# A change to a kernel

A Trainium2 kernel in raw Bass. Each change is traced through the code before it is run; then its result is given, and at the end why.

## The inputs

From the reference program:

~~~python
D_MODEL = 1024
BATCH = 1
SEQ = 512
DEPTH = 1
SSM_WIDTH = 512
SSM_GROUP = 16
SSM_GROUPS = SSM_WIDTH // SSM_GROUP
SSM_STATE = 64
DT_MIN = 0.001
DT_MAX = 0.1
N_HEADS = 8
N_KV_HEADS = 2
HEAD_DIM = 64
Q_PER_KV = N_HEADS // N_KV_HEADS
ATTN_WIDTH = N_HEADS * HEAD_DIM
KV_WIDTH = N_KV_HEADS * HEAD_DIM
WINDOW = 128
BLOCK = 128
SPLITS = (SSM_WIDTH,
          SSM_WIDTH + ATTN_WIDTH,
          SSM_WIDTH + ATTN_WIDTH + KV_WIDTH,
          SSM_WIDTH + ATTN_WIDTH + 2 * KV_WIDTH,
          SSM_WIDTH + ATTN_WIDTH + 2 * KV_WIDTH + D_MODEL)
IN_COLS = SSM_WIDTH + ATTN_WIDTH + 2 * KV_WIDTH + 2 * D_MODEL
N_GROUPS = 4
EXPERTS_PER_GROUP = 4
N_EXPERTS = N_GROUPS * EXPERTS_PER_GROUP
TOP_K = 2
D_EXPERT = 256
EPS = 1e-6
NEG = -1e30
kernel_name = "hybrid_s5_swa_sink_hmoe"
~~~

The reference program's inputs, by name, type and shape:

~~~text
x: float32 [1, 512, 1024]
norm_mix: float32 [1, 1024]
w_in: float32 [1, 1024, 3328]
ssm_lam_re: float32 [1, 32, 64]
ssm_lam_im: float32 [1, 32, 64]
ssm_log_dt: float32 [1, 32]
ssm_b_re: float32 [1, 32, 64, 16]
ssm_b_im: float32 [1, 32, 64, 16]
ssm_c_re: float32 [1, 32, 16, 64]
ssm_c_im: float32 [1, 32, 16, 64]
ssm_d: float32 [1, 512]
w_ssm_glu_val: float32 [1, 512, 1024]
w_ssm_glu_gate: float32 [1, 512, 1024]
q_norm: float32 [1, 64]
k_norm: float32 [1, 64]
attn_sinks: float32 [1, 8]
w_attn_up: float32 [1, 512, 1024]
w_out: float32 [1, 1024, 1024]
norm_ffn: float32 [1, 1024]
w_coarse: float32 [1, 1024, 4]
w_fine: float32 [1, 1024, 16]
w_expert_up: float32 [1, 16, 1024, 512]
w_expert_down: float32 [1, 16, 256, 1024]
~~~

## The kernel

This version passes the check below. Parts that the changes do not touch are left out, as marked.

~~~python
import math
from contextlib import ExitStack
import concourse.bass as bass
from concourse import mybir
F32 = mybir.dt.float32
F32R = mybir.dt.float32r
I32 = mybir.dt.int32
U32 = mybir.dt.uint32
ALU = mybir.AluOpType
ACT = mybir.ActivationFunctionType
AX_X = mybir.AxisListType.X
P = 128
# ... lines 13 to 19 left out
def hybrid_layer(nc, x, norm_mix, w_in, lam_re, lam_im, log_dt, b_re, b_im, c_re, c_im, d_skip,
                 w_glu_val, w_glu_gate, q_norm, k_norm, sinks, w_attn_up, w_out, norm_ffn,
                 w_coarse, w_fine, w_up, w_down, out):
    SEQ, D = x.shape[1], x.shape[2]
    DC = D // P
    TT = SEQ // P
# ... lines 26 to 29 left out
    ST = GROUPS * STATE // P
    SPC = ST // CT_
    SUB = 4
    CH = SEQ // SUB
    TCH = 2 * GCH
    HEADS, HD = sinks.shape[1], q_norm.shape[1]
    KVH = 2
    QPK = HEADS // KVH
    AW = HEADS * HD
    KW = KVH * HD
# ... lines 40 to 51 left out
    h2_rows = nc.dram_tensor("h2_rows", [SEQ, D], F32, kind="Internal").ap()
    out_rows = out[0]
    with ExitStack() as ctx:
        def sb(name, shape, dt=F32):
            return ctx.enter_context(nc.sbuf_tensor(name, shape, dt))
        def sem(name):
            return ctx.enter_context(nc.semaphore(name))
        SLOT = DC * 512
        DOWN = 2 * D
        SSM_FLOATS = 2 * 512 + 2 * 512 + 2 * SPC * (SUB + 1) * TCH + 512 + 2 * 512 + 2 * 512 + 2 * 512 + 6 * 512
        PIECE = DC * 256
        sizes = dict(raw=2 * PIECE, pair=4 * PIECE, ht=2 * SLOT, uz=CT_ * 512, qy=4 * 512, gs=SLOT, ga=SLOT, u4=ST * CH,
                     att=3 * 1024, v=TT * KW, kt=KVH * SEQ, rot=4 * SPC * CH // 2, ssm=max(SSM_FLOATS, 4 * DOWN + 6 * 256))
        arena_at = (nc.sbuf_base + 31) // 32 * 32
        front = ("raw", "pair", "ht")
# ... lines 67 to 72 left out
        def part(name, start, size, /, **dims):
            o = at[name] + start
            v = arenas[0][:, o:o + size] if name in front else arenas[1][:, o - n_front:o - n_front + size]
            if dims:
                v = v.rearrange("row (%s) -> row %s" % (" ".join(dims), " ".join(dims)),
                                **{k: d for k, d in list(dims.items())[1:]})
            return v
        def rounded(name, where, start, shape):
            return nc.alloc_sbuf_tensor_at(name, shape, F32R, offset=arena_at + 4 * (at[where] + start))
        raw = [part("raw", s * PIECE, PIECE) for s in range(2)]
        places = [("pair", 0), ("pair", 2 * PIECE), ("ht", 0), ("ht", 2 * PIECE)]
        split = rounded("split", "pair", 0, [P, 2, 2, 2, PIECE])
        q_split = rounded("q_split", "gs", 0, [P, 2, 2, PIECE])
        o_split = rounded("o_split", "ssm", 0, [P, 2, 2, PIECE])
        w_high = [split[:, s // 2, s % 2, 0] for s in range(4)] + [w[:, s, 0] for w in (q_split, o_split) for s in range(2)]
        w_low = [split[:, s // 2, s % 2, 1] for s in range(4)] + [w[:, s, 1] for w in (q_split, o_split) for s in range(2)]
        out_halves = [[w[:, :, f] for f in range(2)] for w in (o_split, split[:, 1])]
        h_high = rounded("h_high", "ht", 0, [P, DC, SEQ])
        h_low = rounded("h_low", "ht", SLOT, [P, DC, SEQ])
        m_high = rounded("m_high", "gs", 0, [P, DC, SEQ])
        m_low = rounded("m_low", "ga", 0, [P, DC, SEQ])
        down = [part("ssm", s * DOWN, DOWN, k=2, n=D) for s in range(4)]
        HALF = SLOT // 2
        up_high = [rounded(f"up_high{s}", "gs", s * HALF, [P, HALF]) for s in range(3)]
        x_in = part("gs", 0, SLOT, t=TT, d=D)
        xn = part("ga", 0, SLOT, t=TT, d=D)
        mix_gain = part("qy", 0, D)
        ffn_gain = part("kt", 0, D)
        x2 = part("uz", 0, SLOT, t=TT, d=D)
        ts_gate = part("gs", 0, SLOT, m=DC, t=SEQ)
        ta_gate = part("ga", 0, SLOT, m=DC, t=SEQ)
        uT = part("uz", 0, CT_ * 512, c=CT_, j=SUB, n=CH)
        zT = part("uz", 0, CT_ * 512, c=CT_, t=SEQ)
        qT = part("qy", 0, 4 * 512, h=4, t=SEQ)
        u4 = part("u4", 0, ST * CH, s=ST, n=CH)
        qk_raw = [part("att", 512 * i, 512, h=HEADS, d=HD) for i in range(2)]
        qk_sq = [part("att", 1024 + 512 * i, 512, h=HEADS, d=HD) for i in range(2)]
        qk_nrm = [part("att", 2048 + 512 * i, 512, h=HEADS, d=HD) for i in range(2)]
        v_tok = part("v", 0, TT * KW, t=TT, n=KW)
        kT = part("kt", 0, KVH * SEQ, g=KVH, t=SEQ)
        probs = [part("att", 1024 * i, 1024, h=QPK, k=2 * P) for i in range(2)]
        pT = part("att", 2048, 1024, f=2, h=QPK, q=P)
        def R(i):
            return part("att", i * P, P)[0:ST, :]
        o = 0
        ssm = {}
        for name, n in [("Bre", 512), ("Bim", 512), ("Cre", 512), ("Cim", 512), ("CL", 2 * SPC * (SUB + 1) * TCH), ("toep", 512), ("Ec", 512), ("Es", 512),
                        ("w1T", 1024), ("w1", 1024)] + [(f"t{i}", 512) for i in range(4)] + [("Sre", 512), ("Sim", 512)]:
            ssm[name] = (o, n)
            o += n
        def spart(name, start=0, size=None, /, **dims):
            return part("ssm", ssm[name][0] + start, size or ssm[name][1], **dims)
        Bre, Bim = (spart(n, s=ST, c=TCH) for n in ("Bre", "Bim"))
        Cre, Cim = (spart(n, s=ST, c=TCH) for n in ("Cre", "Cim"))
        NCL = SPC * (SUB + 1) * TCH
        CLre, CLim = (spart("CL", f * NCL, NCL, s=SPC, j=SUB + 1, c=TCH) for f in range(2))
        toep = spart("toep", q=SPC, n=SUB * TCH)
        Ec, Es = spart("Ec", q=SPC, n=CH), spart("Es", q=SPC, n=CH)
        w1T = spart("w1T", f=2, q=SPC, n=P)
        w1 = spart("w1", f=2, q=SPC, i=SUB, c=TCH)
        tb = [spart(f"t{i}", q=SPC, n=CH) for i in range(4)]
        Sre, Sim = spart("Sre", q=SPC, n=CH), spart("Sim", q=SPC, n=CH)
        xg = [part("raw", D * i, D) for i in range(2)]
        xgT = [part("raw", 2 * D + D * i, D, k=DC, n=P) for i in range(2)]
# ... lines 137 to 144 stand in the diff
        dn_high = [rounded("dn_high", "att", 0, [P, D])] * (NE - 1) + [rounded("dn_high_last", "ga", 0, [P, D])]
        dn_low = [rounded(f"dn_low{s}", "ssm", s * DOWN, [P, D]) for s in range(4)]
        th_e = [part("ssm", 4 * DOWN + 256 * i, 256) for i in range(2)]
        a1_e = [part("ssm", 4 * DOWN + 512 + 256 * i, 256) for i in range(2)]
        act_e = [part("ssm", 4 * DOWN + 1024 + 256 * i, 256) for i in range(2)]
        pick = [rounded(f"pick{i}", "rot", 512 * i, [P, TT, CAP])[:] for i in range(2)]
        ident = sb("ident", [P, P])
        before = sb("before", [P, P], F32R)
        ones = sb("ones", [P, P], F32R)
        slot_no = sb("slot_no", [P, CAP])
        neg_dist = sb("neg_dist", [P, 2 * P], F32R)
        dist_raw = part("rot", 0, 2 * P)
        slope_eye = rounded("slope_eye", "ga", SLOT - HEADS * P, [P, HEADS, P])
        tok_id = sb("tok_id", [P, TT])
        par_i = sb("par_i", [P, 1], I32)
        par = sb("par", [P, 3])
        half_col = sb("half_col", [P, 16])
        halfpi = sb("halfpi", [P, 1])
        d_col = sb("d_col", [P, CT_])
        qg = sb("qg", [P, 3])
        sink = sb("sink", [P, HEADS])
        ssq = sb("ssq", [P, 3 * TT])
        gain_col = sb("gain_col", [P, DC])
        rstd = sb("rstd", [P, 2 * TT])
        qss = sb("qss", [P, 2 * TT, HEADS])
        qrs = sb("qrs", [P, 2 * TT, HEADS])
        ldt = sb("ldt", [ST, 2, 2])
        prm = sb("prm", [P, 7, ST])
        b_raw = spart("Sre", 0, 512, f=2, s=ST, h=GCH)
        c_raw = spart("Sim", 0, 512, f=2, c=CT_, p=STATE)
        c_exp = part("ga", 0, 1024, f=2, c=CT_, g=2, p=STATE)
        pw = sb("pw", [P, 2, SUB + 1, ST])
        pw_down = sb("pw_down", [P, 2, SUB - 1, ST])
        e1 = sb("e1", [P, 2, 3, ST])
        sc_t = sb("sc_t", [P, 6, ST])
        et = part("rot", 0, 4 * SPC * CH // 2, f=4, s=SPC, n=CH // 2)
        weight_tmp = sb("weight_tmp", [P, SPC, SUB * TCH])
        smx = sb("smx", [P, 2, 6, QPK])
        rw = sb("rw", [P, DC, NG + NE])
        GT = TT * (NG + 1)
        beats = part("att", 0, GT * EPG * EPG, g=GT, n=EPG * EPG)
        rank = part("att", 320, GT * EPG, t=TT, g=NG + 1, e=EPG)
        lg = part("att", 400, GT * EPG, g=GT, e=EPG)
        below = part("att", 480, GT * EPG, g=GT, e=EPG)
        kept = part("att", 560, TT * NE, t=TT, e=NE)
        top = part("att", 624, GT)
        best_group = part("att", 644, TT * NG, t=TT, g=NG)
        both_sums = part("att", 660, 4 * TT, f=4, t=TT)
        chosen = rounded("chosen", "att", 704, [P, TT, NE])
        tg = rounded("tg", "att", 1024, [P, NE, TT, 4])
        pos = sb("pos", [P, NE, TT])
        flag_f = sb("flag_f", [P, 1])
        flag = sb("flag", [1, 1], I32)
        idx_all = sb("idx_all", [P, NE], U32)
        idx_half = sb("idx_half", [P, 2, NE - HALVED], U32)
        gate_all = sb("gate_all", [P, NE])
        idx = sb("idx", [P, 2], U32)
        gate = sb("gate", [P, 1])
        def bank(name):
            return ctx.enter_context(nc.psum_tensor(name, [P, 512], F32))
        pj = [bank("pj0"), bank("pj1")]
        tp = [bank("tp0"), bank("tp1")]
        sc = [bank("sc0"), bank("sc1")]
        mb = [bank("m0"), bank("m1")]
        const_ready = sem("const_ready")
        small_loaded, rows_loaded = sem("small_loaded"), sem("rows_loaded")
        mix_gain_loaded, ffn_gain_loaded = sem("mix_gain_loaded"), sem("ffn_gain_loaded")
        x_loaded = [sem(f"x_loaded{t}") for t in range(TT)]
        x_again = sem("x_again")
        ring_loaded = [sem(f"ring_loaded{s}") for s in range(12)]
        raw_loaded = [sem("raw_loaded0"), sem("raw_loaded1")]
        high_done, low_done = sem("high_done"), sem("low_done")
        h_high_done = sem("h_high_done")
        zy_high, zy_low = sem("zy_high"), sem("zy_low")
        m_high_done, m_low_done = sem("m_high_done"), sem("m_low_done")
        down_loaded = [sem(f"down_loaded{s}") for s in range(4)]
        sq_done = sem("sq_done")
        var_done = sem("var_done")
        rstd_done = sem("rstd_done")
        xn_done = sem("xn_done")
        pj_full, tp_full = sem("pj_full"), sem("tp_full")
        pj_free = [sem("pj_free0"), sem("pj_free1")]
        tp_free = [sem("tp_free0"), sem("tp_free1")]
        uT_done, u4_loaded = sem("uT_done"), sem("u4_loaded")
        qk_evac, qk_var, qk_rstd, qk_norm = sem("qk_evac"), sem("qk_var"), sem("qk_rstd"), sem("qk_norm")
        v_done, qT_done = sem("v_done"), sem("qT_done")
        gates_done = sem("gates_done")
        sc_full, m_ready, exp_done, p_done = (sem(n) for n in ("sc_full", "m_ready", "exp_done", "p_done"))
        slopes_done = sem("slopes_done")
        sum_ready = sem("sum_ready")
        pT_done, av_done = sem("pT_done"), sem("av_done")
        prm_act, prm_dve = sem("prm_act"), sem("prm_dve")
        rows_done, cexp_done, bbd_done = (sem(n) for n in ("rows_done", "cexp_done", "bbd_done"))
        rot_done = sem("rot_done")
        e_done = sem("e_done")
        w1_done, w1T_done, cl_done, toep_done = (sem(n) for n in ("w1_done", "w1T_done", "cl_done", "toep_done"))
        bu_full, bu_read, S_done = sem("bu_full"), sem("bu_read"), sem("S_done")
        y_full, y_evac, z_full, yv_done = (sem(n) for n in ("y_full", "y_evac", "z_full", "yv_done"))
        z_sq, z_arg, z_th, z_done = (sem(n) for n in ("z_sq", "z_arg", "z_th", "z_done"))
        mg_full, mg_act, mg_free, merged_done = (sem(n) for n in ("mg_full", "mg_act", "mg_free", "merged_done"))
        x2_done = sem("x2_done")
        n2_done, h2_scaled, h2T_done, lg_full = (sem(n) for n in ("n2_done", "h2_scaled", "h2T_done", "lg_full"))
        h2_stored = [sem(f"h2_stored{t}") for t in range(TT)]
        r_dve, r_act, r_pe = sem("r_dve"), sem("r_act"), sem("r_pe")
        route_done, flag_done = sem("route_done"), sem("flag_done")
        dve_chain, pool_chain = sem("dve_chain"), sem("pool_chain")
        pick_done, idx_full, idx_done = (sem(n) for n in ("pick_done", "idx_full", "idx_done"))
        gathered = [sem("gathered0"), sem("gathered1")]
        x2_stored, y_added = sem("x2_stored"), sem("y_added")
        half_added = [sem("half_added0"), sem("half_added1")]
        xt_full, xt_done, th_done, act_done = (sem(n) for n in ("xt_full", "xt_done", "th_done", "act_done"))
        up_high_done, up_low_done = sem("up_high_done"), sem("up_low_done")
        xt_high_done = sem("xt_high_done")
        at_full, at_done, dn_full, y_scaled = (sem(n) for n in ("at_full", "at_done", "dn_full", "y_scaled"))
        o_pick, o_idxf, o_idx, o_gath, o_xt, o_xtd, o_up = (sem(n) for n in ("o_pick", "o_idxf", "o_idx", "o_gath", "o_xt", "o_xtd", "o_up"))
        o_th, o_act, o_at, o_atd, o_dn, o_y, o_st, o_w, o_pos = (sem(n) for n in ("o_th", "o_act", "o_at", "o_atd", "o_dn", "o_y", "o_st", "o_w", "o_pos"))
        gather_turn = sem("gather_turn")
        half_used = sem("half_used")
        first_idx, shares_done = sem("first_idx"), sem("shares_done")
        dn_high_done, dn_low_done, at_low_done = (sem(n) for n in ("dn_high_done", "dn_low_done", "at_low_done"))
        pj_order, tp_order = [], []
        for t in range(TT):
            tp_order += [("h", t, f) for f in range(2)]
        pj_order += [("u", c) for c in range(CT_)]
        tp_order += [("prm",), ("ct", 0), ("ct", 1)]
        for j in range(2 * TT):
            pj_order += [("qkv", j)]
            if j >= 2:
                tp_order += [("qkt", j - 2)]
        tp_order += [("qkt", j) for j in range(2 * TT - 2, 2 * TT)]
        for i in range(2 * DC + 1):
            if i < 2 * DC:
                pj_order += [("gate", i)]
            if i % 4 == 0 and i < 2 * DC:
                tp_order += [("w", i // 4, 0), ("w", i // 4, 1)]
            if i % 4 == 2:
                tp_order += [("k", i // 4)]
            if i % 2 == 1:
                tp_order += [("pt", i // 2, f) for f in range(2 if i // 2 >= KVH else 1)]
            if i % 2 == 0 and i >= 2:
                pj_order += [("av", i // 2 - 1)]
        n_pj, n_tp = len(pj_order), len(tp_order)
        def uses(order, key):
            n = order.index(key)
            return n, n % 2, n // 2
        KV0 = SSM_W + AW
        G0 = KV0 + 2 * KW
        pieces = [("in", 0), ("in", 256), ("in", KV0), ("in", SSM_W), ("in", SSM_W + 256)] + \
                 [("in", G0 + 256 * i) for i in range(DC)] + [("merge", P * m) for m in range(DC)] + \
                 [("out", 256 * i) for i in range(D // 256)]
        NP = len(pieces)
        P_U, P_QKV, P_G, P_M, P_OUT = 0, 2, 5, 5 + DC, 5 + 2 * DC
        NOUT = NP - P_OUT
        SPLITS = {0: P_QKV + 2, TT + 1: P_G}
        def split_place(n):
            if P_QKV < n < P_G:
                return 4 + n - P_QKV - 1
# ... lines 302 to 309 stand in the diff
        def piece_size(n):
            return 3 * 512 if pieces[n][0] == "merge" else PIECE
        def piece_used(eng, n):
            if n < P_QKV:
                eng.wait_ge(pj_full, pj_order.index(("u", 2 * n + 1)) + 1)
            elif n < P_G:
                eng.wait_ge(pj_full, pj_order.index(("qkv", TT - 1 if n == P_QKV else 2 * TT - 1)) + 1)
            elif n < P_M:
                eng.wait_ge(pj_full, pj_order.index(("gate", 2 * (n - P_G) + 1)) + 1)
            elif n < P_OUT:
                eng.wait_ge(mg_full, 3 * (n - P_M + 1))
            else:
                eng.wait_ge(pj_full, n_pj + 2 * TT * ((n - P_OUT) // 2 + 1))
        UNITS = [(hf, t) for hf in range(2) for t in range(TT)]
        BY_PIECE = (0, len(UNITS) - 1)
        def out_bank(u, i):
            if u in BY_PIECE:
                return pj[i][:, 0:256]
            return pj[(u + 1) % 2][:, i * 256:(i + 1) * 256]
        def turned_bank(u, i):
            if u == BY_PIECE[1]:
                return tp[(u + i) % 2][:, 0:2 * P]
            return tp[u % 2][:, 2 * P * i:2 * P * (i + 1)]
        def low_ready(eng, n):
            eng.wait_ge(low_done, n + 1)
        def piece_loads(n):
            return sum(16 * (3 if pieces[j][0] == "merge" else 1) for j in range(n % 2, n + 1, 2))
        def split_high(n):
            nc.scalar.wait_ge(raw_loaded[n % 2], piece_loads(n))
            if n >= P_OUT + 2:
                piece_used(nc.scalar, P_OUT - 1)
            elif P_QKV < n < P_G:
                nc.scalar.wait_ge(tp_full, tp_order.index(("ct", 1)) + 1)
            elif 2 <= n < P_OUT:
                piece_used(nc.scalar, n - 4 if P_G <= n < P_G + 2 else n - 2)
            z = piece_size(n)
            nc.scalar.activation(w_high[split_place(n)][:, 0:z], raw[n % 2][:, 0:z], ACT.Copy).then_inc(high_done, 1)
        def split_low(eng, n):
            eng.wait_ge(high_done, n + 1)
            z = piece_size(n)
            s = split_place(n)
            eng.tensor_tensor(w_low[s][:, 0:z], raw[n % 2][:, 0:z], w_high[s][:, 0:z].bitcast(F32), ALU.subtract
                              ).then_inc(low_done, 1)
        def all_added(eng):
            eng.wait_ge(y_added, 16 * HALVED)
            for h in range(2):
                eng.wait_ge(half_added[h], 16 * (NE - HALVED))
        def y_bank(e, h):
            return (tp if e == NE - 1 else mb)[h][:]
        LAST_LISTS = len(LISTS) - 3
        def list_at(k):
            return 192 + 8 * k
        def piece_w(n, /, **dims):
            z = piece_size(n)
            pat = "p (%s) -> p %s" % (" ".join(dims), " ".join(dims))
            return [w[split_place(n)][:, 0:z].rearrange(pat, **dims) for w in (w_high, w_low)]
        def zy_parts(dst):
            early = slice(0, SEQ - P)
            return [(dst[:, 0:CT_ - 1, :], zT[:, 0:CT_ - 1, :]), (dst[:, CT_:, early], qT[:, :, early]),
                    (dst[:, CT_:, SEQ - P:], qT[:, :, SEQ - P:]), (dst[:, CT_ - 1, :], zT[:, CT_ - 1, :])]
        def merge_banks(m):
            return [pj[0], sc[0], mb[0]] if m % 2 == 0 else [pj[1], sc[1], mb[1]]
        def merge_tmp(m):
            return part("att", (m % 2) * 1536, 1536, f=3, t=SEQ)
        def bc(v, shape):
            return v.broadcast_to(shape)
        block = ctx.enter_context(nc.Block())
        ctx.enter_context(nc.allow_non_contiguous_dma(reason="small parameters"))
        @block.sync
        def _(sp):
            for t in range(TT):
                sp.dma_start(x_in[:, t, :], x[0, t * P:(t + 1) * P, :]).then_inc(x_loaded[t], 16)
            def load_piece(n):
                kind, c0 = pieces[n]
                if n >= 2:
                    low_ready(sp, n - 2)
                done = raw_loaded[n % 2]
                if kind == "merge":
                    v = raw[n % 2][:, 0:1536].rearrange("p (f k n) -> p f k n", f=3, k=4)
                    for f, w in enumerate((w_glu_gate, w_glu_val, w_attn_up)):
                        sp.dma_start(v[:, f], w[0, :, c0:c0 + P].rearrange("(k p) n -> p k n", p=P)).then_inc(done, 16)
                else:
                    w = w_in if kind == "in" else w_out
                    sp.dma_start(raw[n % 2].rearrange("p (k n) -> p k n", k=DC),
                                 w[0, :, c0:c0 + 256].rearrange("(k p) n -> p k n", p=P)).then_inc(done, 16)
            load_piece(0)
            load_piece(1)
            for f, m in enumerate((b_re, b_im)):
                v = m[0].rearrange("(s g) p h -> g p s h", g=2)
                for gl in range(2):
                    sp.dma_start(b_raw[gl * STATE:(gl + 1) * STATE, f], v[gl]).then_inc(small_loaded, 16)
            for f, m in enumerate((c_re, c_im)):
                sp.dma_start(c_raw[:, f], m[0].rearrange("(c g) h p -> (g h) c p", c=CT_)).then_inc(small_loaded, 16)
            sp.dma_start(d_col[:], d_skip[0].rearrange("(k p) -> p k", p=P)).then_inc(small_loaded, 16)
            for h in range(2):
                sp.dma_start(qg[h * HD:(h + 1) * HD, 0:1], q_norm[0].rearrange("(p o) -> p o", o=1)).then_inc(small_loaded, 16)
                sp.dma_start(qg[h * HD:(h + 1) * HD, 1:2], k_norm[0].rearrange("(p o) -> p o", o=1)).then_inc(small_loaded, 16)
            sp.dma_start(sink[:], sinks[0:1, :].broadcast_to([P, HEADS])).then_inc(small_loaded, 16)
            sp.dma_start(gain_col[:], norm_ffn[0].rearrange("(k p) -> p k", p=P)).then_inc(small_loaded, 16)
            sp.dma_start(rw[:, :, 0:NG], w_coarse[0].rearrange("(k p) n -> p k n", p=P)).then_inc(small_loaded, 16)
            sp.dma_start(rw[:, :, NG:NG + NE], w_fine[0].rearrange("(k p) n -> p k n", p=P)).then_inc(small_loaded, 16)
            load_piece(2)
            load_piece(3)
            load_piece(4)
            sp.wait_ge(uT_done, CT_)
            for j in range(SUB):
# ... lines 416 to 432 stand in the diff
            for i in range(4):
                load_half(i)
            piece_used(sp, P_OUT)
# ... lines 436 to 445 stand in the diff
                load_half(i)
            for e in range(NE):
                for i in range(NH + 2 * e, min(NH + 2 * e + 2, 2 * NE)):
                    sp.wait_ge(half_used, i - NH + 1)
                    load_half(i)
                if 1 <= e <= NE - 4:
                    sp.wait_ge(dn_full, e)
                    load_down(e + 3)
            sp.wait_ge(flag_done, 1)
            over = sp.value_load(flag[0:1, 0:1], min_val=0, max_val=1)
            with sp.If(over > 0):
                with sp.Fori(0, MORE) as j:
                    with sp.Fori(0, NE) as e:
                        sp.wait_ge(o_dn, j * NE + e + 1)
                        sp.dma_start(whole_up.rearrange("p (a m) -> p a m", m=2 * 512),
                                     w_up[0, bass.ds(e, 1)].rearrange("e (a p b) n -> p (e a) (b n)", p=P, b=2)).then_inc(o_w, 16)
                        sp.dma_start(down[0], w_down[0, bass.ds(e, 1)].rearrange("e (k p) n -> p (e k) n", p=P)).then_inc(o_w, 16)
                sp.wait_ge(o_st, 16 * MORE * NE)
            sp.wait_ge(x2_stored, 16 * TT)
            all_added(sp)
            for t in range(TT):
                sp.wait_ge(h2_stored[t], 16)
        @block.gpsimd
        def _(g):
            n_pool = [0]
            def link(ins):
                n_pool[0] += 1
                ins.then_inc(pool_chain, 1)
                g.wait_ge(pool_chain, n_pool[0])
            g.memset(half_col[:], -0.5).then_inc(const_ready, 1)
            g.memset(halfpi[:], math.pi / 2).then_inc(const_ready, 1)
            link(g.memset(ident[:], 0.0))
            g.affine_select(out=ident[:], in_=ident[:], compare_op=ALU.not_equal, fill=1.0, base=0,
                            pattern=[[-1, P]], channel_multiplier=1).then_inc(const_ready, 1)
            g.iota(par_i[:], pattern=[[0, 1]], base=0, channel_multiplier=1).then_inc(const_ready, 1)
            g.wait_ge(const_ready, 1)
            def inverse_root(dst, src, width, ready, n, done):
                g.wait_ge(ready, n)
                g.tensor_tensor(dst, src, half_col[:, 0:width], ALU.pow).then_inc(done, 1)
            for t in range(TT):
                inverse_root(rstd[:, t:t + 1], ssq[:, t:t + 1], 1, var_done, t + 1, rstd_done)
            link(g.memset(ones[:].bitcast(F32), 1.0))
            g.affine_select(out=before[:], in_=ones[:].bitcast(F32), compare_op=ALU.is_gt, fill=0.0, base=0,
                            pattern=[[1, P]], channel_multiplier=-1).then_inc(const_ready, 1)
            g.iota(slot_no[:], pattern=[[1, CAP]], base=-2 * SEQ, channel_multiplier=0,
                   allow_small_or_imprecise_dtypes=True).then_inc(const_ready, 1)
            g.iota(tok_id[:], pattern=[[P, TT]], base=-SEQ, channel_multiplier=1,
                   allow_small_or_imprecise_dtypes=True).then_inc(const_ready, 1)
            link(g.iota(dist_raw, pattern=[[1, 2 * P]], base=-P, channel_multiplier=-1,
                        allow_small_or_imprecise_dtypes=True))
            link(g.affine_select(out=dist_raw, in_=dist_raw, compare_op=ALU.is_ge, fill=-HIDE, base=P,
                                 pattern=[[-1, 2 * P]], channel_multiplier=1))
            g.affine_select(out=neg_dist[:], in_=dist_raw, compare_op=ALU.is_ge, fill=-HIDE, base=-1,
                            pattern=[[1, 2 * P]], channel_multiplier=-1).then_inc(const_ready, 1)
            g.wait_ge(const_ready, 8)
            def rotations(c):
                first_rotations(c)
# ... lines 503 to 549 left out
            def add_halves(e):
                rows = out_rows.rearrange("t (h d) -> (t h) d", h=2)
                for h in range(2):
# ... lines 553 to 557 left out
                    g.indirect_dma_start(rows, bass.IndirectOffsetOnAxis(idx_half[:, h, e - HALVED:e - HALVED + 1], 0),
                                         y_out[e % 2][:, h * 512:(h + 1) * 512], None, compute_op=ALU.add,
                                         bounds_check=2 * SEQ - 1, oob_is_err=False).then_inc(half_added[h], 16)
            def add_rows(e):
# ... lines 562 to 566 left out
                g.indirect_dma_start(out_rows, bass.IndirectOffsetOnAxis(idx_all[:, e:e + 1], 0), y_out[e % 2], None,
                                     compute_op=ALU.add, bounds_check=SEQ - 1, oob_is_err=False).then_inc(y_added, 16)
            for t in range(TT):
                g.wait_ge(h2_stored[t], 16)
# ... lines 571 to 584 left out
            with g.If(over > 0):
                all_added(g)
                with g.Fori(0, MORE * NE) as b:
# ... lines 588 to 593 left out
                    g.indirect_dma_start(out_rows, bass.IndirectOffsetOnAxis(idx[:, 0:1], 0), y_out[0], None,
                                         compute_op=ALU.add, bounds_check=SEQ - 1, oob_is_err=False).then_inc(o_st, 16)
        @block.scalar
        def _(act):
# ... lines 598 to 600 left out
            act.dma_start(mix_gain, norm_mix[0:1, :].broadcast_to([P, D])).then_inc(mix_gain_loaded, 16)
# ... lines 602 to 605 left out
            act.activation(R(6), R(2), ACT.Exp, scale=float(SUB)).then_inc(prm_act, 1)
            for t in range(TT):
                act.wait_ge(x_loaded[t], 16)
                act.activation(xn[:, t, :], x_in[:, t, :], ACT.Square, accum_out=ssq[:, t:t + 1]).then_inc(sq_done, 1)
# ... lines 610 to 620 left out
            act.activation(R(8), R(9), ACT.Sin, scale=-1.0, bias=halfpi[0:ST, :]).then_inc(prm_act, 1)
# ... lines 622 to 632 left out
            for j in range(2 * TT):
# ... lines 634 to 638 left out
                act.activation(qk_sq[j % 2][:, 0:W // HD, :], pj[b][:, 0:W], ACT.Square).then_inc(qk_evac, 1)
# ... lines 640 to 644 left out
            for h in range(HEADS):
                act.activation(slope_eye[:, h, :], ident[:], ACT.Copy, scale=2.0 ** (-8.0 * (h + 1) / HEADS)).then_inc(slopes_done, 1)
# ... lines 647 to 650 left out
            for i in range(2 * DC + 1):
                if i < 2 * DC:
# ... lines 653 to 655 left out
                    act.activation(dst, pj[b][:], ACT.Tanh, scale=0.5).then_inc(pj_free[b], 1)
# ... lines 657 to 698 left out
                    W = 2 * P if a >= KVH else P
                    act.wait_ge(m_ready, 2 * (a + 1))
                    if a >= 2:
                        act.wait_ge(tp_full, uses(tp_order, ("pt", a - 2, 1 if (a - 2) >= KVH else 0))[0] + 1)
                    for h in range(QPK):
                        act.activation(probs[a % 2][:, h, 0:W], sc[h % 2][:, (h // 2) * 2 * P:(h // 2) * 2 * P + W], ACT.Exp,
                                       bias=smx[:, a % 2, 1, h:h + 1],
                                       accum_out=smx[:, a % 2, 4, h:h + 1]).then_inc(exp_done, 1)
                    act.activation(smx[:, a % 2, 3, :], smx[:, a % 2, 2, :], ACT.Exp).then_inc(exp_done, 1)
                if i % 2 == 0 and i < 2 * DC:
                    a = i // 2
                    W = 2 * P if a >= KVH else P
                    act.wait_ge(sum_ready, a + 1)
                    for h in range(QPK):
                        act.activation(probs[a % 2][:, h, 0:W], probs[a % 2][:, h, 0:W], ACT.Copy,
                                       scale=smx[:, a % 2, 5, h:h + 1]).then_inc(p_done, 1)
                if i % 4 == 0 and i >= 4:
                    c = i // 4 - 1
                    act.wait_ge(yv_done, c + 1)
                    act.activation(tb[2], tb[1], ACT.Square).then_inc(z_sq, 1)
                    act.wait_ge(z_arg, c + 1)
                    act.activation(tb[2], tb[2], ACT.Tanh, scale=GELU_IN).then_inc(z_th, 1)
                if i % 4 == 3:
                    c = i // 4
                    act.wait_ge(y_full, c + 1)
                    act.activation(tb[0], mb[0][:], ACT.Copy).then_inc(y_evac, 1)
                if i % 2 == 1:
                    a = i // 2
                    if a:
                        act.wait_ge(pj_full, uses(pj_order, ("av", a - 1))[0] + 1)
                    for f in range(2 if a >= KVH else 1):
                        n, b, _ = uses(tp_order, ("pt", a, f))
                        act.wait_ge(tp_full, n + 1)
                        act.activation(pT[:, f], tp[b][:], ACT.Copy).then_inc(tp_free[b], 1)
                        act.wait_ge(tp_free[b], uses(tp_order, ("pt", a, f))[2] + 1)
                        act.sem_inc(pT_done, 1)
                    if a == NQ - 1:
                        high_zy(1, av_done, NQ - KVH)
            high_zy(3, z_done, CT_)
            def merged_high(m):
                act.wait_ge(merged_done, m + 1)
                act.activation(m_high[:, m, :], merge_tmp(m)[:, 1, :], ACT.Copy).then_inc(m_high_done, 1)
            for m in range(DC):
                split_high(P_M + m + 1)
                if m:
                    merged_high(m - 1)
                if m == DC - 1:
                    split_high(P_OUT + 1)
                act.wait_ge(mg_full, 3 * m + 2)
                if m >= 2:
                    act.wait_ge(mg_free, m - 1)
                act.activation(merge_tmp(m)[:, 0, :], merge_banks(m)[0][:], ACT.Tanh, scale=0.25).then_inc(mg_act, 1)
            merged_high(DC - 1)
            for n in range(P_OUT + 2, NP):
# ... lines 753 to 761 stand in the diff
                if t >= 2:
                    act.wait_ge(h2_stored[t - 2], 16)
                act.wait_ge(n2_done, 2 * (t + 1))
                act.wait_ge(rstd_done, TT + t + 1)
                act.activation(h2[t % 2], xg[t % 2], ACT.Copy, scale=rstd[:, TT + t:TT + t + 1]).then_inc(h2_scaled, 1)
                act.wait_ge(h2_scaled, t + 1)
                act.dma_start(h2_rows[t * P:(t + 1) * P, :], h2[t % 2]).then_inc(h2_stored[t], 16)
                act.dma_start(out_rows[t * P:(t + 1) * P, :], x2[:, t, :]).then_inc(x2_stored, 16)
            def high_up(e, h):
                i = 2 * e + h
                act.wait_ge(ring_loaded[i % NH], 16 * (i // NH + 1))
                if i >= 3:
                    act.wait_ge(half_used, i - 2)
                act.activation(up_high[i % 3][:], ring[i % NH], ACT.Copy).then_inc(up_high_done, 1)
            def high_rows(e):
                for f in range(2):
                    act.wait_ge(xt_full, e * 2 + (f + 1))
                    act.activation(xt_high[:, 4 * f:4 * f + 4, :], tp[f][:].rearrange("p (k n) -> p k n", k=4),
                                   ACT.Copy).then_inc(xt_high_done, 1)
            def turned_act(e):
                act.wait_ge(at_full, e + 1)
                act.activation(actT[e % 2][:, 1, :], sc[1][:, P:2 * P], ACT.Copy).then_inc(at_done, 1)
                act.activation(at_high[e % 2][:], sc[1][:, 0:P], ACT.Copy).then_inc(at_done, 1)
            def high_down(e):
                act.wait_ge(down_loaded[e % 4], 16 * (e // 4 + 1))
                if e == NE - 1:
                    act.wait_ge(half_used, 2 * e)
# ... lines 789 to 794 stand in the diff
                    if e >= HALVED + 2:
                        act.wait_ge(half_added[h], 16 * (e - 1 - HALVED))
                    act.wait_ge(dn_full, e + 1 + (h if e == NE - 1 else 0))
                    act.activation(y_out[b][:, h * 512:(h + 1) * 512], y_bank(e, h), ACT.Copy,
                                   scale=gate_all[:, e:e + 1]).then_inc(y_scaled, 1)
            def step(e):
                if e + 1 < NE:
                    high_up(e + 1, 0)
                if e >= 2:
                    rows_out(e - 2)
                if e >= 1:
                    high_down(e - 1)
                if e + 1 < NE:
                    high_up(e + 1, 1)
                if e >= 1:
                    turned_act(e - 1)
                if e == NE - 1:
                    high_down(e)
                    rows_out(e - 1)
                act.wait_ge(half_used, 2 * e + 2)
                act.activation(th_e[e % 2], pj[e % 2][:, 0:DE], ACT.Tanh, scale=0.5).then_inc(th_done, 1)
                if e + 1 < NE:
                    high_rows(e + 1)
            high_up(0, 0)
            high_up(0, 1)
            act.wait_ge(r_dve, 1)
            act.activation(below, below, ACT.Exp).then_inc(r_act, 1)
            high_rows(0)
            for e in range(NE):
                step(e)
            turned_act(NE - 1)
            rows_out(NE - 1)
            act.wait_ge(flag_done, 1)
            over = act.value_load(flag[0:1, 0:1], min_val=0, max_val=1)
            with act.If(over > 0):
                all_added(act)
                with act.Fori(0, MORE) as j:
                    with act.Fori(0, NE) as e:
                        act.wait_ge(o_up, j * NE + e + 1)
                        act.activation(th_e[0], pj[0][:, 0:DE], ACT.Tanh, scale=0.5).then_inc(o_th, 1)
                        act.wait_ge(o_at, j * NE + e + 1)
                        act.activation(actT[0], sc[1][:, 0:2 * P].rearrange("p (k n) -> p k n", k=2), ACT.Copy).then_inc(o_atd, 1)
                        act.wait_ge(o_dn, j * NE + e + 2)
                        for h in range(2):
                            act.activation(y_out[0][:, h * 512:(h + 1) * 512], mb[h][:], ACT.Copy,
                                           scale=gate[:, 0:1]).then_inc(o_y, 1)
                        act.wait_ge(o_st, (j * NE + e + 1) * 16)
        @block.vector
        def _(v):
            n_dve = [0]
            def mark(ins):
                n_dve[0] += 1
                ins.then_inc(dve_chain, 1)
            def settle():
                v.wait_ge(dve_chain, n_dve[0])
# ... lines 850 to 856 left out
            def gained(hf, t):
                if hf == 0 and t == 0:
# ... lines 859 to 861 left out
                if hf == 0 and t >= 2:
                    v.wait_ge(h2_scaled, t - 1)
                cols = slice(hf * 512, (hf + 1) * 512)
                v.wait_ge(x2_done, 2 * (TT * hf + t + 1))
                tt(xg[t % 2][:, cols], x2[:, t, cols], ffn_gain[:, cols], ALU.mult).then_inc(n2_done, 1)
            def variance2(t):
                v.wait_ge(sq_done, TT + TT + t + 1)
# ... lines 869 to 880 left out
            def row_piece(u, i):
                hf, t = UNITS[u]
                p_ = 2 * hf + i
                xs = x2[:, t, p_ * 256:(p_ + 1) * 256]
# ... lines 885 to 909 left out
            for t in range(TT + 2):
                if t < TT:
                    v.wait_ge(sq_done, t + 1)
                    mean_var(ssq[:, t:t + 1], D)
# ... lines 914 to 1192 left out
            for m in range(DC):
# ... lines 1194 to 1198 left out
                if m == DC - 1:
                    split_low(v, P_OUT + 1)
# ... lines 1201 to 1212 left out
            split_low(v, P_OUT + 2)
# ... lines 1214 to 1216 left out
            split_low(v, P_OUT + 3)
            turned2(1)
            for u in range(2, 2 * TT - 1):
                hf, t = UNITS[u]
                if hf:
# ... lines 1222 to 1224 left out
                if hf:
# ... lines 1226 to 1278 left out
            def low_up(e, h):
                i = 2 * e + h
                v.wait_ge(up_high_done, i + 1)
                tt(up_low[i % NH][:], ring[i % NH], up_high[i % 3][:].bitcast(F32), ALU.subtract).then_inc(up_low_done, 1)
# ... lines 1283 to 1372 left out
        def _(pe):
# ... lines 1374 to 1499 left out
            def chunk_inputs(c):
# ... lines 1501 to 1505 left out
                for q in range(SPC):
                    for f in range(2):
                        ins = pe.matmul(mb[f][:, q * P:(q + 1) * P], w1T[:, f, q, :], u4[:, c * SPC + q, :], start=True, stop=True)
                ins.then_inc(bu_full, 1)
            def chunk_outputs(c):
# ... lines 1511 to 1513 left out
                for q in range(SPC):
                    dst = yb[:, :, q * TCH:(q + 1) * TCH]
                    pe.matmul(dst, u4[:, c * SPC + q, :], toep[:, q, :], start=q == 0, stop=False, skip_group_check=True)
# ... lines 1517 to 1577 left out
            def turn_rows2(u, i):
                hf, t = UNITS[u]
# ... lines 1580 to 1584 left out
                for k in range(2):
                    c0 = hf * 512 + (2 * i + k) * P
                    ins = pe.transpose(turned_bank(u, i)[:, k * P:(k + 1) * P], x2[:, t, c0:c0 + P], ident[:])
                ins.then_inc(tp_full, 1)
            def router(u):
                hf, t = UNITS[u]
                for k in range(4):
                    if k % 2 == 0:
                        pe.wait_ge(h2T_done, 2 * u + k // 2 + 1)
                    ins = pe.matmul(sc[0][:, t * (NG + NE):(t + 1) * (NG + NE)], x2T[u % 2][:, k, :], rw[:, 4 * hf + k, :],
                                    start=u == 0 and k == 0, stop=hf == 1 and k == 3, skip_group_check=True)
                ins.then_inc(lg_full, 1)
            def out_piece(u, i, ks):
                hf, t = UNITS[u]
                w = piece_w(P_OUT + 2 * hf + i, k=DC, n=256)
# ... lines 1600 to 1605 left out
            def out_pair(u, ks):
                hf, t = UNITS[u]
                tok = slice(t * P, (t + 1) * P)
                w2 = [x.rearrange("p s (k n) -> p s k n", k=DC) for x in out_halves[hf]]
# ... lines 1610 to 1612 left out
            piece_ready(P_OUT)
            out_piece(0, 0, range(DC - 1))
            piece_ready(P_OUT + 1)
# ... lines 1616 to 1619 left out
            for u in range(1, 2 * TT - 1):
                if u == TT:
                    piece_ready(P_OUT + 2)
                    piece_ready(P_OUT + 3)
# ... lines 1624 to 1683 left out
            def up(e, ks):
                if e >= 2:
                    pe.wait_ge(act_done, e * 2 - 2)
                for k in ks:
# ... lines 1688 to 1690 left out
                    w = [x[:].rearrange("p (k n) -> p k n", k=DC // 2) for x in (up_high[i % 3], up_low[i % NH])]
# ... lines 1692 to 1808 left out
~~~

## The check

Each version is built for the chip and then run in the instruction-level simulator with its race detector on. The run must end, and the outputs must be finite and agree with the reference within bounds. A version can fail by a data race, a semaphore race, a deadlock, NaN or inf, wrong values, a read of memory that it has not written, or a refusal by the build. The simulator fills memory that was never written with NaN and refuses most reads of bytes that still belong to an earlier tile.

## Change 1, to the kernel above

~~~diff
--- before.py
+++ after.py
@@ -137,8 +137,8 @@
         x2T = [part("rot", 512 * i, 512, k=4, n=P) for i in range(2)]
         whole_up = part("pair", 0, SLOT)
         xt_high, xt_low = rounded("xt_high", "raw", 2 * D, [P, DC, P]), rounded("xt_low", "raw", 3 * D, [P, DC, P])
-        h2 = [part("u4", D * i, D) for i in range(2)]
         y_out = [part("att", 1280 + D * i, D) for i in range(2)]
+        h2 = y_out
         actT = [part("att", 1280 + 2 * D + 256 * i, 256, k=2, n=P) for i in range(2)]
         at_high = [rounded(f"at_high{i}", "att", 1280 + 2 * D + 256 * i, [P, P]) for i in range(2)]
         at_low = [rounded(f"at_low{i}", "att", 1792 + 2 * D + P * i, [P, P]) for i in range(2)]
@@ -302,8 +302,8 @@
             if n >= P_OUT:
                 return (6, 7, 2, 3)[n - P_OUT]
             return n % 2
-        slots = [(name, HALF * i) for name in ("pair", "ht") for i in range(4)] + \
-                [("ga", HALF), ("u4", 0), ("uz", 0), ("uz", HALF)]
+        slots = [("pair", HALF * i) for i in range(4)] + [("u4", 0)] + \
+                [("ht", HALF * i) for i in range(4)] + [("ga", HALF), ("uz", 0), ("uz", HALF)]
         NH = len(slots)
         ring = [part(name, o, HALF) for name, o in slots]
         up_low = [rounded(f"up_low{s}", name, o, [P, HALF]) for s, (name, o) in enumerate(slots)]
@@ -416,17 +416,19 @@
                 for q in range(SPC):
                     sp.dma_start(u4[j * TCH:(j + 1) * TCH, q::SPC, :],
                                  uT[q * TCH:(q + 1) * TCH, :, j, :]).then_inc(u4_loaded, 16)
+            def load_half(i):
+                e, h = i // 2, i % 2
+                sp.dma_start(ring[i % NH].rearrange("p (a m) -> p a m", m=2 * 512),
+                             w_up[0, e, h * 512:(h + 1) * 512, :].rearrange("(a p b) n -> p a (b n)", p=P, b=2)
+                             ).then_inc(ring_loaded[i % NH], 16)
             for n in range(5, NP):
                 if n == P_OUT:
                     sp.wait_ge(zy_low, 4)
                     sp.dma_start(ffn_gain, norm_ffn[0:1, :].broadcast_to([P, D])).then_inc(ffn_gain_loaded, 16)
                     sp.dma_start(x2[:, :, :], x[0].rearrange("(t p) d -> p t d", p=P)).then_inc(x_again, 16)
                 load_piece(n)
-            def load_half(i):
-                e, h = i // 2, i % 2
-                sp.dma_start(ring[i % NH].rearrange("p (a m) -> p a m", m=2 * 512),
-                             w_up[0, e, h * 512:(h + 1) * 512, :].rearrange("(a p b) n -> p a (b n)", p=P, b=2)
-                             ).then_inc(ring_loaded[i % NH], 16)
+                if n == P_OUT + 1:
+                    load_half(4)
             def load_down(e):
                 sp.dma_start(down[e % 4], w_down[0, e].rearrange("(k p) n -> p k n", p=P)).then_inc(down_loaded[e % 4], 16)
             piece_used(sp, P_OUT - 1)
@@ -436,10 +438,12 @@
             for e in range(4):
                 load_down(e)
             piece_used(sp, P_OUT + 2)
+            for i in range(5, 8):
+                load_half(i)
             for t in range(TT):
                 sp.wait_ge(h2_stored[t], 16)
             sp.wait_ge(gathered[0], 16)
-            for i in range(4, 10):
+            for i in range(8, 10):
                 load_half(i)
             sp.wait_ge(x2_stored, 16 * TT)
             for i in range(10, 12):
@@ -753,9 +757,9 @@
                 split_high(n)
             for u, (hf, t) in enumerate(UNITS):
                 act.wait_ge(x2_done, 2 * (u + 1))
-                if u >= 4:
-                    act.wait_ge(sq_done, TT + u - 3)
-                act.activation(part("att", u % 4 * 512, 512), x2[:, t, hf * 512:(hf + 1) * 512], ACT.Square, scale=D ** -0.5,
+                if u >= 2:
+                    act.wait_ge(sq_done, TT + u - 1)
+                act.activation(part("att", u % 2 * 512, 512), x2[:, t, hf * 512:(hf + 1) * 512], ACT.Square, scale=D ** -0.5,
                                accum_out=ssq[:, TT * (1 + hf) + t:TT * (1 + hf) + t + 1]).then_inc(sq_done, 1)
                 if hf == 0:
                     continue
@@ -789,6 +793,9 @@
                 act.activation(dn_high[e][:], down[e % 4][:, 0, :], ACT.Copy).then_inc(dn_high_done, 1)
             def rows_out(e):
                 b = e % 2
+                if e == 0:
+                    for t in range(TT):
+                        act.wait_ge(h2_stored[t], 16)
                 if 2 <= e < HALVED + 2:
                     act.wait_ge(y_added, 16 * (e - 1))
                 for h in range(2):
~~~

### Trace

1. The diff, hunk by hunk.
- `h2 = y_out`: h2 moves from `u4` (2 × D floats) to `att` 1280..3328. The order of the two lines is kept legal: `y_out` is defined first.
- `slots`: the new order is pair 0-3, u4, ht 0-3, ga, uz 0, uz HALF, still 12 entries. `ring`, `up_low` and `ring_loaded` follow.
- `load_half` is defined earlier, and `load_half(4)` is issued after `load_piece(P_OUT + 1)`; it writes `u4`.
- After `piece_used(sp, P_OUT + 2)`, halves 5..7 are loaded (ht 0, 1, 2) before the h2_stored waits; then 8..9 (ht 3, ga HALF).
- Squares use two scratch places `att` 0..1024 in place of four (0..2048), and wait `sq_done >= TT + u - 1` from u = 2.
- `rows_out(0)` waits for all `h2_stored`.

2. Sizes. D = 1024, DC = 8, TT = 4, SLOT = 4096, HALF = 2048, PIECE = 2048. `pair` and `ht` hold 8192 floats each, and `places` puts split places 0..3 at pair 0, pair 4096, ht 0, ht 4096. Each place holds high (2048) and low (2048). `u4` holds ST × CH = 16 × 128 = 2048 floats, since GROUPS*STATE/P = 32*64/128 = 16 and CH = 512/4 = 128. So slot ("u4", 0) of HALF = 2048 fits exactly. No storage grows.

3. Does `load_half(4)` overwrite `u4` while it is still read? Readers of u4 are PE `chunk_inputs(c)` and `chunk_outputs(c)`, plus the old h2, which is gone. Before it, sp runs `load_piece(P_OUT + 1)`, which waits `low_ready(sp, P_OUT - 1)`: low_done >= P_OUT. At n == P_OUT it also waits `zy_low >= 4`, and zy parts follow `high_zy(3, z_done, CT_)`, where z_done counts all CT_ = 4 chunks. z depends on y: `act.wait_ge(y_full, c + 1)` precedes the copy of `mb[0]`, and y_full is raised after PE's chunk_outputs. PE matmuls finish in program order by the Trainium skill's TensorE page, and chunk_outputs reads u4 for the final c. All u4 reads are therefore done before zy_low reaches 4. The chain is transitive across engines: PE to ACT/DVE to sp. Closed.

4. Who wrote u4? The `u4_loaded` DMAs; PE must wait for them before reading, so their writes also precede the chain. Does any other buffer alias u4? The printed lists name `u4`, formerly h2, and the ring. Closed.

5. `load_half(4)` on `ring_loaded[4]`: i % 12 = 4, first load brings it to 16, and `high_up(2, 0)` waits `ring_loaded[4] >= 16`. The next load of slot 4 is i = 16, issued after `half_used >= 16 - 12 + 1 = 5`, which means half 4 was used. The count is 16 * (16 // 12 + 1) = 32. Closed. Each i from 0 to 11 is still loaded once: 4 early, 0..3, 5..7, 8..9, 10..11.

6. Halves 0..3 go to pair 0..8192, as before, after `piece_used(sp, P_OUT - 1)`. Pair place 1 (4096) held merge pieces by n % 2; place 0 likewise. The out pieces sit at `(6, 7, 2, 3)`: o_split in `ssm` for P_OUT and P_OUT + 1, and ht 0 and ht 4096 for P_OUT + 2 and +3. Unchanged.

7. Halves 5, 6, 7 go to ht 0, 2048, 4096. Those bytes hold out piece P_OUT + 2 (ht 0..4096) and P_OUT + 3 (ht 4096..8192). The wait before is `piece_used(sp, P_OUT + 2)`: `pj_full >= n_pj + 2 * TT * ((n - P_OUT) // 2 + 1)`, with (2 // 2 + 1) = 2, so n_pj + 16. Total out uses: UNITS = 8 of 2 pieces each, 16 signals. So n_pj + 16 is the end of all out-projection matmuls, for both pieces 2 and 3. The ht bytes are read by PE only up to then. Do ACT or DVE write there later? `split_high(P_OUT+3)` and `split_low` precede PE's use. Closed for reads of the split.

8. What else lies in ht? `h_high`, `h_low` are last read by the merge products, before the out products. Previously slots 4..7 (ht) waited for h2_stored and gathered[0]; was that needed for ht? In the old order, 4..9 held ht 0..3, ga HALF, u4. u4 needed h2_stored since h2 lay there. ga HALF still comes after the waits as i = 9 (slot 9 = ga HALF). The `gathered[0]` wait is retained before 8 and 9. Does `ht` hold anything read in routing? Printed names in `ht`: places, `h_high`, `h_low`, ring and `up_low`. `xg`, `xgT` and `xt_high` lie in `raw`. `x2T` and `pick` are in `rot`. With those, nothing else printed lies in `ht`. Closed.

9. `up_low[s]` aliases the ring at the same place; `low_up` writes `up_low[i % NH]` in place after `up_high_done`. Both lists come from the same slots, so they agree. `up_high[2]` is at gs 4096, which is ga 0 if ga follows gs, so it does not meet ga HALF; the slot keeps its own region, only its index changes 8 to 9. Half 9 is loaded after the same gathered[0] wait as before. `dn_high_last` at "ga" 0 is shared with up_high[2], guarded by `half_used >= 2*e`. Unchanged. uz slots keep indices 10 and 11, loaded after x2_stored.

10. Other uses of ring indices: `high_up` uses `ring[i % NH]`, and PE uses `up_low[i % NH]`. `whole_up` at pair 0 (SLOT = 4096, covering slots 0, 1) in the overflow loop follows `o_dn`; the steady path is over. Half indices there: 2*NE = 32 halves, 20..31 last in slots. Slots 0 and 1 again hold pair 0 and 2048, as before. Closed.

11. sp order: could the new earlier waiting or loading deadlock? `load_half(4)` waits on nothing. Loads 5..7 come after waits sp already made. `rows_out(0)` waits h2_stored on ACT; ACT itself issued those DMAs in the loop before, each after `h2_scaled`, so they finish regardless. Closed.

12. Now `h2` at att 1280..3328: what else lives there at that time? The square scratch was att 0..2048, now 0..1024. In the second half, u = 4..7, the square for u and the h2 write for t alternate. With 0..1024, no meeting h2. Routing buffers: `beats` att 0..320 (GT = 20, 16 each), `rank` 320, `lg` 400, `below` 480, `kept` 560, `top` 624, `both_sums` 660..676, `chosen` 704..768, `tg` at 1024..1280 (NE 16 × TT 4 × 4 = 256). All end at 1280. `dn_high` att 0..1024. `y_out` 1280..3328, actT 3328..., at_low 3840.... The att size is 3072 in `sizes`: `att=3 * 1024`.

13. That size makes y_out[1] at 2304..3328 pass the end of `att` into the next region, `v` (TT * KW = 512), then `kt` (1024), `rot`. In the order of `sizes`, att, v, kt, rot: v is 3072..3584 and kt 3584..4608. y_out[1] spills into v by 256, which is dead after attention. But actT at 3328..3840 and at_low at 3840..4096 reach kt: kt holds `ffn_gain` (1024). h2[1] reaches 3328 only, so it does not touch ffn_gain at 3584. Lines 67 to 72, holding the layout, are left out; the printed dict order supports this.

14. Is h2 written after earlier users of att 1280..3328? The last of those are `merge_tmp(m)`: 0..1536 and 1536..3072. `merged_high(7)` on ACT reads merge_tmp(1)[:, 1, :] and DVE works on it earlier. First h2 write is in u = 4 (hf = 1, t = 0), after `n2_done >= 2` and `rstd_done`. x2_done depends on output matmuls, which read m_high and m_low; m_low is computed by DVE from merge_tmp and PE waits on it. So all merge_tmp reads precede x2_done. `v_tok` and `kT` reads ended at attention. Closed. First square scratch for u = 0 also follows x2_done of unit 0, as before.

15. Square scratch: u = 2 waits sq_done >= 4 + 1 = 5, i.e. unit 0 finished (TT + 1). u = 7 waits 10, unit 5 is the 6th: 4 + 6 = 10. Writes to the same place are ordered. Increments are all on ACT in order. Closed. The `att` 0..1024 versus DVE routing scratch (`lg`, `both_sums`): the old squares already covered 0..2048, so the set shrinks; routing waits on logits of the last units or `sq_done` 12.

16. h2 readers and writers across t: h2[t % 2] write for t >= 2 waits `h2_stored[t-2] >= 16`. DMA read waits `h2_scaled >= t+1`. Does PE or DVE read h2? PE transposes x2, not h2. Now `tg` 1024..1280 misses h2 by exactly zero overlap; at 1280 h2[0] begins. Closed.

17. Writers over h2 before storage: `y_out` by rows_out, from e = 0, with all four stores awaited. rows_out(1) is later on ACT. The writer of y_out in the printed code is ACT, `y_bank` copies, at both parities; the overflow loop also writes on ACT later. Other writers near: `actT[e%2]` at 3328+ and at_high 3328, at_low 3840: outside h2's 1280..3328. `act_e` and `th_e` are in `ssm`. `dn_high` 0..1024 is disjoint. Closed.

18. Semaphore races: ring_loaded is per slot, with one DMA in flight for each. ACT's extra waits on h2_stored have one increment each of 16. Closed.

19. Weighing. The riskiest access is half 4 into `u4` before the out projections, closed by `sp.wait_ge(zy_low, 4)`; the next is h2 in `y_out`, closed by the `h2_stored` waits in `rows_out(0)`. Left-out lines could hide another user of ht or att. The forecast is a pass.

Verdict before the run: it passes the check (chance of passing: 83 in 100).

### Result

The version passed the check. It also gave the right result on a Trainium2 chip.

## Why change 1 passed

A near version failed with a data race:

~~~text
RaceCondition: Single-core race (core 0)
WRITE(arena_back) without proper synchronization with prior op WRITE(arena_back) that updates x_again to 16, but this WRITE only waited on x_again >= 0. Both are SDMA packets (numbered per (queue, engine) ring, over the whole run, in the order their producers registered them): prior is packets on HWDGE queue of SP (qSPDynamicHW) engines 0,1,2,3,4,5,6,7,8,9,10,11,12,13,14,15 (#73 on engine 0); current is packets on HWDGE queue of SP (qSPDynamicHW) engines 0,1,2,3,4,5,6,7,8,9,10,11,12,13,14,15 (#77 on engine 0): same ring (engine 0), but no packet from #73 up to (not including) #77 carries DMB o [cut]
[cut]
~~~

From that version to this one:

~~~diff
--- before.py
+++ after.py
@@ -212,5 +212,5 @@
         x_loaded = [sem(f"x_loaded{t}") for t in range(TT)]
         x_again = sem("x_again")
-        ring_loaded = [sem(f"ring_loaded{s}") for s in range(13)]
+        ring_loaded = [sem(f"ring_loaded{s}") for s in range(12)]
         raw_loaded = [sem("raw_loaded0"), sem("raw_loaded1")]
         high_done, low_done = sem("high_done"), sem("low_done")
@@ -303,5 +303,5 @@
                 return (6, 7, 2, 3)[n - P_OUT]
             return n % 2
-        slots = [("pair", HALF * i) for i in range(4)] + [("u4", 0), ("qy", 0)] + \
+        slots = [("pair", HALF * i) for i in range(4)] + [("u4", 0)] + \
                 [("ht", HALF * i) for i in range(4)] + [("ga", HALF), ("uz", 0), ("uz", HALF)]
         NH = len(slots)
@@ -429,6 +429,5 @@
                 load_piece(n)
                 if n == P_OUT + 1:
-                    for i in range(4, 6):
-                        load_half(i)
+                    load_half(4)
             def load_down(e):
                 sp.dma_start(down[e % 4], w_down[0, e].rearrange("(k p) n -> p k n", p=P)).then_inc(down_loaded[e % 4], 16)
@@ -440,13 +439,13 @@
                 load_down(e)
             piece_used(sp, P_OUT + 2)
-            for i in range(6, 8):
+            for i in range(5, 8):
                 load_half(i)
             for t in range(TT):
                 sp.wait_ge(h2_stored[t], 16)
             sp.wait_ge(gathered[0], 16)
-            for i in range(8, 11):
+            for i in range(8, 10):
                 load_half(i)
             sp.wait_ge(x2_stored, 16 * TT)
-            for i in range(11, 13):
+            for i in range(10, 12):
                 load_half(i)
             for e in range(NE):
~~~

The easiest break is the early `load_half(4)`, issued before the last two output pieces are even loaded.

It is safe because slot 4 is `("u4", 0)`. `u4` holds 16 × 128 = 2048 floats, exactly one `HALF`, and `h2` no longer lies there. sp has already passed `sp.wait_ge(zy_low, 4)` at `P_OUT`. By the printed `high_zy(3, z_done, CT_)`, that follows the last S5 chunk and so the matmuls that read `u4`. The lines that raise `zy_low` and `y_full` are left out.

The near version also loaded half 5 there, into `("qy", 0)`. `x2 = part("uz", 0, SLOT, ...)` is 4096 floats, while `uz` has 4 × 512 = 2048, so `x2` also fills `qy`. The x2 DMA, counted on `x_again`, was issued two pieces earlier and sp waits on nothing for it. The message names that DMA as the prior write. The message does not name the current write, but `load_half(5)` is the only SP load before the `x2_stored` wait that meets the bytes of `x2`. It is also the fourth DMA that sp issues after the `x2` DMA, which agrees with #73 and #77 if each DMA takes one number.

The DMA skill page gives the rule: two DMAs on one queue are not ordered, and only a wait on the completion semaphore orders them. Here the ring reaches `qy` only as `("uz", HALF)`, loaded after `sp.wait_ge(x2_stored, 16 * TT)`.

The trace in hindsight. The forecast was right. Steps 2 and 3 decided it: the half fits `u4` exactly, and `zy_low` orders the load after the matmuls that read it. Step 3 rested on left-out lines for where `y_full` and `zy_low` are raised, and step 13 on the unprinted arena layout. Step 4 asked for aliases of `u4` without adding up `x2`, which overruns `uz` by 2048 floats and ends where `gs` begins, short of `u4`. The pass supports those steps in the simulator, and the chip run gave the right result.

To carry over. When a weight load is moved earlier into a reused region, add up the full extent of every view that starts in a neighbouring region, and find a completion wait for any DMA still filling it; sharing the issuing queue gives no order.
